# A change to a kernel

A Trainium2 kernel in raw Bass. Each change is traced through the code before it is run; then its result is given, and at the end why.

## The inputs

From the reference program:

~~~python
D_MODEL = 1024
BATCH = 1
SEQ = 256
DEPTH = 2
HEAD_DIM = 64
ROPE_THETA = 10000.0
RMS_EPS = 1e-6
N_BRANCH = 3
A_HEADS = 6
A_WIDTH = A_HEADS * HEAD_DIM
A_BLOCK = 256
A_TOPK = 3
A_QCHUNK = 32
B_HEADS = 6
B_WIDTH = B_HEADS * HEAD_DIM
B_KV_DIM = HEAD_DIM
B_TOPK = 256
B_IDX_HEADS = 4
B_IDX_DIM = HEAD_DIM
B_QCHUNK = 128
C_GROUPS = ((128, 1), (512, 4), (2048, 16))
C_SLOTS = 4
C_HEADS = C_SLOTS * len(C_GROUPS)
C_WIDTH = C_SLOTS * HEAD_DIM
C_BLOCK = 128
IN_SPLITS = (A_WIDTH, A_WIDTH, A_WIDTH, A_WIDTH,
             B_WIDTH, B_KV_DIM, B_KV_DIM, B_WIDTH, B_IDX_HEADS * B_IDX_DIM, B_IDX_DIM, B_IDX_HEADS,
             C_HEADS * HEAD_DIM, C_HEADS * HEAD_DIM, C_HEADS * HEAD_DIM, C_WIDTH,
             N_BRANCH * D_MODEL)
IN_WIDTH = sum(IN_SPLITS)
IN_OFFSETS = tuple(int(o) for o in np.cumsum(IN_SPLITS)[:-1])
CTX_LEN = 256
GRID_W = 64
N_MIXERS = 2
FFN_DIM = 2816
N_FOURIER_GROUPS = 4
FOURIER_GROUP_DIM = D_MODEL // N_FOURIER_GROUPS
N_MOD = 9
def setup_inputs(seed=0):
    out = dict(first_inputs(seed))
    for name, value in second_inputs(seed + 1).items():
        if name != "x":
            out[name + "_2"] = value
    return out
def setup_inputs(seed=0):
    import zlib
    import numpy as np
    out = dict(_drawn_inputs(seed))
    spreads = {}
    factors = {'norm_g': 3.55,
     'final_norm_g': 2.718,
     'ada_b_2': 3.807,
     'norm_g_2': 5.257,
     'final_g_2': 7.962,
     'four_b_2': 55.212}
    for name, (base, spread) in spreads.items():
        noise = np.random.default_rng([zlib.crc32(name.encode()), seed]).standard_normal(out[name].shape)
        drawn = base * np.exp(spread * noise) if base else spread * noise
        out[name] = jnp.asarray(drawn.astype(out[name].dtype))
    for name, factor in factors.items():
        out[name] = (out[name] * factor).astype(out[name].dtype)
    return out
~~~

## The kernel

This version passes the check below. Parts that the changes do not touch are left out, as marked.

~~~python
from contextlib import ExitStack, contextmanager
import numpy as np
import concourse.bass as bass
from concourse import mybir
F32 = mybir.dt.float32
F32R = mybir.dt.float32r
F16 = mybir.dt.float16
BF16 = mybir.dt.bfloat16
ACT = mybir.ActivationFunctionType
ALU = mybir.AluOpType
AX_X = mybir.AxisListType.X
P = 128
D = 1024
KT = D // P
T = 256
# ... lines 16 to 31 left out
LINE = 16
# ... lines 33 to 36 left out
WD = tuple((k * P, 0) for k in DOWN)
WD_LAST = tuple((k * P, LINE) for k in DOWN)
BINS = T + 1
EVEN, ODD = T // 2 + 1, T // 2 - 1
# ... lines 41 to 43 left out
UNSCALED = 2 * RING
RH = 4
RDV = 512
ADA = 9 * KT
HALF = KT // 2 * P
PAIRS = FT
CLASSIC = 2
NS = PAIRS - CLASSIC
# ... lines 52 to 65 left out
T_LOWS_BY_POOL = ((1, 0), (3, 0), (3, 1), (1, 1))
# ... lines 67 to 69 left out
QK, VN, GATE, MIXG, BR, OUT = 24, 12, 8, 24, 8, 8
# ... lines 71 to 73 left out
ADA_L = QK // 2
ADA_F = 40
ADA_H = LAYERS * ADA_L
# ... lines 77 to 79 left out
MASK = {("tri", 0): (0, 128), ("d4", 0): (128, 128), ("d16", 0): (256, 128),
# ... lines 81 to 136 left out
COLS = {}
# ... lines 138 to 153 left out
def turns(eng, count, *tallies):
    kept = [(t, t.base, t.n) for t, _ in tallies]
    with eng.Fori(0, count) as i:
# ... lines 157 to 162 left out
def program(nc, xT_d, cols_d, cond_d, ada_d, w1_d, wv_d, wu_d, wd_d, w2_d, rope_d, mask_d, ident_d, identb_d,
            dft_d, rope2_d, dist_d, mid_d, out_d):
    with ExitStack() as ctx:
# ... lines 166 to 235 left out
        y = a1("y", [P, TT, D])
        picked = a1("picked", [P, 3 * P], BF16)
        rope_rs = a1("rope_rs", [P, 2, T])
        ada = at("ada", [P, 2, D], F32, x_at + 4 * KT * T)
        ada_prod = at("ada_prod", [P, D], F32, sq_at)
# ... lines 241 to 269 left out
        mid_w = a3("mid_w", [P, D])
        mid_wh = a3("mid_w_high", [P, D], F32R)
        mid_wl = a3("mid_w_low", [P, D], F32R)
        middle = a3("middle", [P, 2 * EVEN])
        middle_hi = a3("middle_high", [P, 2 * EVEN], F32R)
        middle_lo = a3("middle_low", [P, 2 * EVEN], F32R)
# ... lines 276 to 285 left out
        fin = at("final", [P, TT, D], F32, h_at)
# ... lines 287 to 359 left out
        middle_copied = sem("middle_copied")
        mid_in = sem("mid_in")
        mid_high = sem("mid_high")
# ... lines 363 to 412 left out
        st_sum = sem("weight_sums_made")
# ... lines 414 to 472 left out
        def gated_tile(f):
            at_ = RDV * (f // 4) + T * (f % 2)
            return tuple(gated_both[:, 2 * part + f % 4 // 2, at_:at_ + T] for part in range(2))
# ... lines 476 to 488 left out
        def st_base(f):
            return 6 * NS * f
# ... lines 491 to 507 left out
        def _(e):
            xT = xT_d.rearrange("(k p) t -> p k t", p=P)
            e.dma_start(cols[:, :], cols_d).then_inc(cols_in, 16)
            def chunk(m, j, widths, src, row):
                e.wait_ge(lo_done, m + 1)
                at_ = sum(w for w, _ in widths[0:j]) if widths is WD else 0
                w = widths[j][0]
                e.dma_start(raw[:, j, 0:w], src[bass.ds(row, 1), :, at_:at_ + w].rearrange("a p n -> p (a n)"))\
                    .then_inc(landed[j], 16)
            def load(m0, n, widths, src, first):
                with e.Fori(0, n // RING) as i:
                    for j in range(RING):
                        chunk(m0 + RING * i + j, j, widths, src, first + (i if widths is WD else RING * i + j))
            def ada_row(r, slot):
                e.wait_ge(ada_done, r + 1)
                e.dma_start(ada[:, slot, :], ada_d[bass.ds(r, 1)].rearrange("a p n -> p (a n)"))\
                    .then_inc(ada_landed[slot], 16)
# ... lines 525 to 547 left out
            for L in range(LAYERS):
                m0, d0, _, _ = of_layer("qk", L)
                w0, r0 = per * L, ADA_L * L
# ... lines 551 to 554 left out
                            e.dma_start(x[:, 0, 2 * k:2 * k + 2, :], xT[:, 2 * k:2 * k + 2, 0:T]).then_inc(x_in[k], 16)
                if L:
                    e.wait_ge(ada_done, 2 + r0)
                e.dma_start(ada[:, :, :], cond_d).then_inc(cond_in, 16)
                if L == 0:
                    for dst, src in ((rope[:, :, :], rope_d.rearrange("p (a t) -> p a t", a=2)),
                                     (ident[:, :], ident_d), (identb[:, :], identb_d), (mask[:, :], mask_d)):
                        e.dma_start(dst, src).then_inc(consts_in, 16)
# ... lines 563 to 570 stand in the diff
                            e.wait_ge(c_silu, 2 * L + slot + 1)
                            ada_row(r0 + slot, slot)
                m1 = m0 + QK
# ... lines 574 to 581 stand in the diff
                load(m1 + VN, 2 * RING, W8, w1_d, w0 + QK)
                if L == LAYERS - 1:
                    e.wait_ge(ada_done, 2 + ADA_H)
                    e.dma_start(x[:, 1, :, :], xT[:, :, T:2 * T]).then_inc(context_in, 16)
                load(m1 + VN + 2 * RING, MIX + BR + OUT - 2 * RING, W8, w1_d, w0 + QK + 2 * RING)
            def unit(f, u, b, buffers):
                h = u // FFN_ROWS if isinstance(u, int) else 0
                e.wait_ge(ada2_done, UNIT_ROWS * f + u + 1)
# ... lines 590 to 592 left out
            def ffn(f):
# ... lines 594 to 596 left out
                if f == ADA_FFNS:
                    load(m1, 2 * NS, W8, wu_d, row0 + 2 * CLASSIC)
# ... lines 599 to 606 left out
                e.wait_ge(chunk_done, 1 + m0 + 2 * CLASSIC)
                for q in range(2):
                    unit(f, 2 + q, 2 + q, ada_up)
                def pair(n, par):
                    for j, ready, count in ((2 * par, lo_a12, NS * f + n - 1), (2 * par + 1, st_copy, 5 * (NS * f + n - 1))):
                        e.wait_ge(ready, count)
                        e.dma_start(raw[:, j, :], wu_d[bass.ds(row0 + 2 * CLASSIC + 2 * n + j % 2, 1), :, :]
                                    .rearrange("a p n -> p (a n)")).then_inc(landed[j], 16)
# ... lines 615 to 621 stand in the diff
                def down_load(o, j):
                    at_ = sum(w for w, _ in WD[0:j])
                    w = WD[j][0]
                    e.dma_start(raw[:, j, 0:w], wd_d[KT * f + o, :, at_:at_ + w]).then_inc(landed[j], 16)
                for j in range(RING):
                    p = NS * f + NS - 2 + j // 2
                    if j % 2 == 0:
                        e.wait_ge(lo_a12, p + 1)
# ... lines 630 to 646 left out
                                u += 1
                        if o + 2 < KT:
                            e.wait_ge(lo_done, d0 + RING * (o + 2) + j + 1)
                            down_load(o + 2, j)
            ffn(0)
            load(later["four"][0], RING, W8, w2_d, 0)
            e.wait_ge(chunk_done, 1 + later["down0"][0] + RING * KT - RING + 1)
            e.dma_start(dft[:, :, :], dft_d[:, 0:2 * BINS].rearrange("p (a t) -> p a t", a=2)).then_inc(tables_in, 16)
# ... lines 655 to 661 stand in the diff
            ffn(1)
            ffn(2)
            load(later["rq"][0], RING, W8, w2_d, KT)
            e.wait_ge(chunk_done, 1 + later["down2"][0] + RING * KT)
            e.dma_start(dist[:, :, :, :], dist_d.rearrange("p (a b t) -> p a b t", a=2, b=4)).then_inc(ret_tables_in, 16)
            e.dma_start(rope2[:, :, :], rope2_d.rearrange("p (a t) -> p a t", a=2)).then_inc(ret_tables_in, 16)
            load(later["rq"][0] + RING, 64 - RING, W8, w2_d, KT + RING)
            ffn(3)
            out_rows = out_d.rearrange("(a p) n -> p a n", p=P)
            for b in range(2):
                for tt, ready in ((0, rows_by_dve), (1, rows_by_act)):
                    part = slice(D // 2 * b, D // 2 * b + D // 2)
# ... lines 674 to 677 left out
        def _(e):
            n_sq, n_scaled, n_shifted = Tally(), Tally(), Tally()
            def split(lap, mm, c, width):
# ... lines 681 to 683 left out
                w, at_ = width
                e.activation(wh[:, c % RING, at_:at_ + w], raw[:, c % RING, 0:w], ACT.Copy).then_inc(hi_done, 1)
            def four_split(c):
                e.wait_ge(four_sum, c + 1)
                e.wait_ge(chunk_done, 1 + later["four"][0] + c - RING + 1)
                e.activation(wh[:, c % RING, 0:CW], four_sums(c), ACT.Copy).then_inc(hi_done, 1)
# ... lines 690 to 729 left out
            e.activation(spare[:, 5:6], eps[:, :], ACT.Copy).then_inc(emptied_a, 4)
            e.wait_ge(cols_in, 16)
            def plain_high(L, k):
                e.activation(hh[:, k, T:2 * T], xk(k, 1)[:, 0, :], ACT.Copy, scale=col("norm_g", L * KT + k))\
# ... lines 734 to 751 left out
            def std(bank):
                e.wait_ge(sq_summed, n_sq())
                e.activation(ps[:, bank, 0:T], ps[:, bank, 0:T], ACT.Sqrt, bias=eps[:, :], scale=1.0 / D)\
# ... lines 755 to 767 left out
            def turned_by_act(n):
# ... lines 769 to 771 left out
                e.activation(pq[:, b, tt, g, :], ps[:, n % 4, 0:BINS], ACT.Copy).then_inc(f1_by_act, 1)
# ... lines 773 to 801 left out
            for L in range(LAYERS):
# ... lines 803 to 805 left out
                def roots(k):
# ... lines 807 to 809 left out
                    e.activation(rs_token[:, :], ps[:, 6, 0:TT], ACT.Sqrt, bias=eps[:, :], scale=1.0 / D)
                    e.activation(ps[:, 7, 0:T], ps[:, 7, 0:T], ACT.Sqrt, bias=eps[:, :], scale=1.0 / D)\
# ... lines 812 to 828 left out
                for c in range(AHEAD, VN + AHEAD):
                    split(lap_of[0] + c // RING, m0 + c, c, WV[0] if c < VN else W8[0])
                    if 0 <= c - TILES_FROM < KT // 2:
                        for k in (2 * (c - TILES_FROM), 2 * (c - TILES_FROM) + 1):
                            e.wait_ge(scaled, n_scaled())
                            e.activation(hh[:, k, 0:T], ps[:, 6 + k % 2, 0:T], ACT.Copy).then_inc(norm_hi, 1)
# ... lines 835 to 865 left out
                for u in range(NU):
# ... lines 867 to 877 left out
                    e.activation(probT[u % 2][:, 0:w], ps[:, 3:5, :].rearrange("p a t -> p (a t)")[:, 0:w],
                                 ACT.Copy).then_inc(copied, 1)
# ... lines 880 to 885 left out
                e.activation(hh[:, f, T:2 * T], hn[:, YT_ORDER.index(f) % 2, 0:T], ACT.Copy).then_inc(norm_hi, 1)
                d0 = of_layer("br", L)[1]
                def merged_high(i, j):
                    e.wait_ge(emptied_d, 4 + d0 + RING * i + j + 1)
                    e.activation(flat(hh, RING * i + j, 0, T), hn[:, j % 2, 0:T], ACT.Copy).then_inc(norm_hi, 1)
                phase(laps("br"), W8, W8, merged_high)
                if L < LAYERS - 1:
                    d0 = of_layer("out", L)[1]
                    def next_high(k):
# ... lines 895 to 898 left out
                        e.activation(hh[:, k, T:2 * T], new, ACT.Copy, scale=col("norm_g", (L + 1) * KT + k))\
# ... lines 900 to 903 left out
                        e.activation(xk(k, 1)[:, 0, :], new, ACT.Copy).then_inc(x_copied, 1)
# ... lines 905 to 930 left out
            def up(f, all_split):
# ... lines 932 to 934 left out
                base, c0, p0 = st_base(f), 5 * NS * f, NS * f
                def lap(n):
                    return (m1 + 2 * n) // RING
                def high_of_raw(n, j, h, s, done):
                    e.wait_ge(landed[j], 16 * lap(n) + 16)
                    e.activation(half_slot(wh, s), raw_half(j, h), ACT.Copy).then_inc(done, 1)
# ... lines 941 to 944 left out
                def in_psum_and_high(c, at_c, source, s):
                    if not (isinstance(c, int) and c < 2):
                        e.wait_ge(lo_sum, c0 + c - 1)
                    e.activation(copy_bank(at_c), source, ACT.Copy)
                    e.activation(half_slot(wh, s), source, ACT.Copy).then_inc(st_copy, 1)
                def sum_high(n, par, which):
                    k = (2, 3, 1, 4).index(which)
                    e.wait_ge(st_sum, 4 * p0 + 4 * n + {3: 1, 1: 2, 2: 3, 4: 4}[which])
# ... lines 953 to 957 left out
                def t_highs(*which):
                    for i, part in which:
                        b = slice(2 * part, 2 * part + 2)
                        if i in (1, 3):
                            n = [x[0:2] for x in T_SUMS[f]].index((i, part))
                            e.wait_ge(t_summed_p, 4 * f + n + 1)
                            e.activation(th[i][:, b, :], t_sum[i][:, b, :], ACT.Copy).then_inc(t_high, 1)
                        else:
                            e.wait_ge(t_summed, 4 * f + T_LOWS_BY_DVE.index((i, part)) + 1)
                            e.activation(th[i][:, b, :], both(t_place(part, i), 2), ACT.Copy).then_inc(t_high, 1)
# ... lines 968 to 970 left out
                def keep_p1(par):
                    e.activation(p1s, ps[:, w_bank(par), 0:T], ACT.Copy).then_inc(p1_kept, 1)
                def keep_u2(n, par):
                    e.wait_ge(act_lat, 1 + p0 + n)
                    e.activation(u2s, ps[:, w_bank(par), 0:T], ACT.Copy).then_inc(u2_kept, 1)
                def keep_u4(par):
                    e.activation(u4s, ps[:, w_bank(par), 0:T], ACT.Copy).then_inc(u4_kept, 1)
# ... lines 978 to 985 left out
                def act_high(*tiles):
                    for t in tiles:
                        e.activation(ah[:, act_high_at(t), :], act[:, t, :], ACT.Copy).then_inc(tile_high, 1)
                def psum_and_high(*tiles):
                    for t in tiles:
                        k = LOW_BY_DVE.index(t)
                        if k < 2:
                            e.wait_ge(lo_sum, c0 + 5 * NS)
                        else:
                            e.wait_ge(tile_low_d, len(LOW_BY_DVE) * f + k - 1)
                        e.activation(copy_bank(k), act[:, t, :], ACT.Copy)
# ... lines 997 to 1061 left out
                with e.Fori(0, NS // 2 - 2) as i:
                    for par in (1, 0):
                        iteration(2 * i + 2 - par, par, True)
                iteration(NS - 3, 1, True, (0,))
                iteration(NS - 2, 0, False, (1,))
                def down_split(c):
                    e.wait_ge(landed[c], 16 * ((d0 + c) // RING) + 16)
                    w, at_ = WD[c]
                    e.activation(wh[:, c, at_:at_ + w], raw[:, c, 0:w], ACT.Copy).then_inc(hi_done, 1)
                n = NS - 1
                e.sem_inc(hi_done, 2 * NS)
                e.wait_ge(act_ctx, 1 + p0 + 4 - CLASSIC)
                e.wait_ge(st_copy, c0 + 5 * NS)
# ... lines 1075 to 1100 left out
                e.wait_ge(act_ctx, 1 + p0 + NS - 1)
                psum_and_high(20)
                e.wait_ge(act_ctx, 1 + p0 + NS)
# ... lines 1104 to 1129 left out
            def down(f, steps, after):
# ... lines 1131 to 1143 left out
                with e.Fori(1, n // RING - 2) as i:
# ... lines 1145 to 1172 left out
            up(0, n_split + 2 * KT)
            down(0, half_norms(0, 1, lambda k, q: flat(hf, k, T * q, T), normed, "four", WIDE, range(KT),
                               turned_between), WIDE)
            for n in (9, 11, 13, 15):
                turned_by_act(n)
            for n in range(8):
                b, g = divmod(n, 4)
# ... lines 1180 to 1192 stand in the diff
                e.wait_ge(emptied_d, 4 + later["four"][1] + o + 1)
                if o >= 2:
                    e.wait_ge(four_added, o - 1)
                e.activation(both(ps[:, 4 + o % 2, :], 2), xk(o, 2), ACT.Square).then_inc(four_squared, 1)
            shift = mod_shift(0, 6)
            def before_ffn1(k):
                if k == KT - 1:
# ... lines 1200 to 1241 left out
            def values_out(k):
# ... lines 1243 to 1248 left out
                for tt in range(2 * TT):
                    e.activation(vr[:, tt, RDV * g:RDV * g + RDV], ps[:, rv_bank(g) + tt, :], ACT.Copy, scale=-1.0 / RDV,
# ... lines 1251 to 1268 left out
            def head_high(h):
                for dv in range(4):
                    e.wait_ge(r_scaled, 4 * h + dv + 1)
                    e.activation(gated_tile(4 * h + dv)[0], yr[:, dv, :], ACT.Copy).then_inc(rhi, 1)
# ... lines 1273 to 1293 left out
            def mixed_tile(o):
                new = ps[:, ro_bank(o), 0:T]
                e.wait_ge(mixed_in, o + 1)
                e.activation(hh[:, o, 0:T], new, ACT.Copy, scale=gain[:, 5, o:o + 1, 0]).then_inc(norm_hi, 1)
# ... lines 1298 to 1300 left out
                e.activation(xk(o, 1)[:, 0, :], new, ACT.Copy).then_inc(mixed_copied, 1)
# ... lines 1302 to 1311 left out
            def gained(o):
                e.wait_ge(emptied_d, 4 + d0 + RING * o + RING)
                e.activation(xg[:, o, :], xk(o, 1)[:, 0, :], ACT.Copy, scale=col("final_g_2", o)).then_inc(x_gained, 1)
# ... lines 1315 to 1324 left out
            e.activation(rs[:, 0:TT], ps[:, 6:8, 0:1].rearrange("p a b -> p (a b)"), ACT.Sqrt, bias=eps[:, :],
                         scale=1.0 / D).then_inc(std_done, 1)
            e.wait_ge(root_inverse, 1)
            for b in range(2):
                e.wait_ge(x_turned, KT // 2 * b + KT // 2)
                e.activation(fin[:, 1, D // 2 * b:D // 2 * b + D // 2], ps[:, 4 + b, :], ACT.Copy, scale=rs[:, 1:2])\
                    .then_inc(rows_by_act, 1)
        @block.gpsimd
        def _(e):
# ... lines 1334 to 1342 left out
            def split(mm, c, width):
                e.wait_ge(hi_done, mm + 1)
                w, at_ = width
                e.tensor_tensor(wl[:, c % RING, at_:at_ + w], raw[:, c % RING, 0:w],
                                wh[:, c % RING, at_:at_ + w].bitcast(F32), ALU.subtract).then_inc(lo_done, 1)
# ... lines 1348 to 1367 left out
            for L in range(LAYERS):
# ... lines 1369 to 1372 left out
                def gated_low(f):
                    n = YT_ORDER.index(f)
                    e.wait_ge(norm_hi, n_nhi())
                    e.tensor_tensor(hl[:, f, T:2 * T], hn[:, n % 2, 0:T], hh[:, f, T:2 * T].bitcast(F32),
                                    ALU.subtract).then_inc(norm_split, 1)
# ... lines 1378 to 1401 left out
                def merged_low(i, j):
                    e.wait_ge(norm_hi, n_nhi())
                    e.tensor_tensor(flat(hl, RING * i + j, 0, T), hn[:, j % 2, 0:T],
                                    flat(hh, RING * i + j, 0, T).bitcast(F32), ALU.subtract)\
# ... lines 1406 to 1409 left out
            def strassen_up(f):
                m0 = later[f"up{f}"][0]
                m1, d0 = m0 + 2 * CLASSIC, later[f"down{f}"][0]
                p0 = NS * f
                def added(which, in0, in1, op):
                    e.tensor_tensor(sums[:, which - 1, :], in0, in1, op).then_inc(st_sum, 1)
                def low(s, j, h, done):
                    e.tensor_tensor(half_slot(wl, s), raw_half(j, h), half_slot(wh, s).bitcast(F32), ALU.subtract)\
# ... lines 1418 to 1421 left out
                def sum3(n, par):
# ... lines 1423 to 1425 left out
                    added(3, raw_half(2 * par, 0), raw_half(2 * par + 1, 0), ALU.subtract)
# ... lines 1427 to 1429 left out
                def sum2(n, par):
                    e.wait_ge(st_sum, 4 * (p0 + n) + 2)
                    added(2, sums[:, 0, :], raw_half(2 * par, 0), ALU.subtract)
                def sum4(n, par):
                    sum_free(n, 3)
                    e.wait_ge(st_sum, 4 * (p0 + n) + 3)
                    added(4, raw_half(2 * par, 1), sums[:, 1, :], ALU.subtract)
                def low_a11(n, par):
                    e.wait_ge(st_a11, p0 + n + 1)
                    low(AT_A11, 2 * par, 0, lo_a11)
                def low_a12(n, par):
                    e.wait_ge(st_a12, p0 + n + 1)
                    low(AT_A12, 2 * par, 1, lo_a12)
                def pair(n, par):
                    sum3(n, par)
                    sum1(n, par)
                    sum2(n, par)
                    low_a11(n, par)
                    sum4(n, par)
                    low_a12(n, par)
                def token_sum(i, part, ready):
                    k1, k2 = slice(2 * part, 2 * part + 2), slice(4 + 2 * part, 6 + 2 * part)
# ... lines 1452 to 1454 left out
                    e.tensor_tensor(t_sum[i][:, k1, :], in0, in1, ALU.subtract).then_inc(t_summed_p, 1)
                def token_low(i, part):
                    b = slice(2 * part, 2 * part + 2)
                    e.wait_ge(t_high, 8 * f + T_HIGHS.index((i, part)) + 1)
                    if i == 1:
                        e.wait_ge(t_summed, 4 * f + part + 1)
                    e.tensor_tensor(tl[i][:, b, :], t_sum[i][:, b, :], th[i][:, b, :].bitcast(F32), ALU.subtract)\
                        .then_inc(t_split_p, 1)
                split(m0 + AHEAD, AHEAD, WIDE[AHEAD])
                sum3(0, 0)
                sum1(0, 0)
                sum2(0, 0)
# ... lines 1467 to 1483 stand in the diff
                def tile_lows(*tiles):
                    for t in tiles:
                        e.wait_ge(tile_high, FT * f + t + 1)
                        e.tensor_tensor(al[:, t, :], act[:, t, :], ah[:, act_high_at(t), :].bitcast(F32), ALU.subtract)\
                            .then_inc(tile_low_p, 1)
                tile_lows(0, 1, 2, 3, 4, 6)
                e.sem_inc(lo_done, 2 * NS)
# ... lines 1491 to 1496 left out
            def ffn(f, halves, up, down, after):
                def act_low(i, j):
# ... lines 1499 to 1501 left out
                    e.tensor_tensor(flat(al, 2 * i + j // 2, 0, halves * T), hn[:, j // 2, 0:halves * T],
                                    flat(ah, 2 * i + j // 2, 0, halves * T).bitcast(F32), ALU.subtract)\
# ... lines 1504 to 1515 left out
            def four_weights(c):
# ... lines 1517 to 1522 left out
                e.tensor_tensor(both_halves[:, HALF:CW], raw_half(j, 0), raw_half(j, 1), ALU.subtract).then_inc(four_sum, 1)
            def four_low(c):
                e.wait_ge(hi_done, later["four"][0] + c + 1)
                e.tensor_tensor(wl[:, c % RING, 0:CW], four_sums(c), wh[:, c % RING, 0:CW].bitcast(F32), ALU.subtract)\
                    .then_inc(lo_done, 1)
            ffn(0, 2, WIDE, WD, WIDE)
            for c0 in (0, RING):
                for c in range(c0, c0 + RING):
# ... lines 1531 to 1544 stand in the diff
            ffn(1, 2, WIDE, WD, W8)
            ffn(2, 2, WIDE, WD, W8)
            phase(later["rq"], W8, WIDE)
            phase(later["rk"], WIDE, WIDE)
            phase(later["rv"], WIDE, W8)
            def head_low(h):
                for dv in range(4):
                    f = 4 * h + dv
                    high, low = gated_tile(f)
                    e.wait_ge(rhi, f + 1)
                    e.tensor_tensor(low, yr[:, dv, :], high.bitcast(F32), ALU.subtract).then_inc(rgn, 1)
# ... lines 1556 to 1565 left out
        def _(e):
# ... lines 1567 to 1580 left out
            def plain_low(L, k):
                e.wait_ge(norm_hi, 4 * KT * L + k + 1)
                e.scalar_tensor_tensor(out=hl[:, k, T:2 * T], in0=xk(k, 1)[:, 0, :], scalar=col("norm_g", L * KT + k),
                                       in1=hh[:, k, T:2 * T].bitcast(F32), op0=ALU.mult, op1=ALU.subtract)\
# ... lines 1585 to 1591 left out
            def first_low(c):
                e.wait_ge(hi_done, c + 1)
                e.wait_ge(lo_done, RING + c)
                here = slice(LINE, LINE + CW)
                e.tensor_tensor(wl[:, c, here], raw[:, c, :], wh[:, c, here].bitcast(F32), ALU.subtract)\
# ... lines 1597 to 1610 left out
            def rotate(bank, table, out1, out2, ready, count):
                pair = ps[:, bank:bank + 2, 0:T]
                cs, sn = (table[:, r:r + 1, :].broadcast_to([P, 2, T]) for r in range(2))
                e.tensor_tensor(both(tn[:, 0, :], 2), pair, cs, ALU.mult).then_inc(dve_step, 1)
                e.tensor_tensor(pair, pair, sn, ALU.mult).then_inc(dve_step, 1)
                own(2)
                e.tensor_tensor(out1, tn[:, 0, 0:T], ps[:, bank + 1, 0:T], ALU.subtract).then_inc(dve_step, 1)
# ... lines 1618 to 1644 left out
            def finish_row(l, row):
                r0, b0 = ADA * l + KT * row, COLS["ada_b"][0] + ADA * l + KT * row
                jn, kind = divmod(row, 3)
                for q in range(2):
                    e.tensor_tensor(mod[:, r0:r0 + KT, q], mod[:, r0:r0 + KT, q], cols[:, b0:b0 + KT], ALU.add)\
# ... lines 1650 to 1655 left out
                for q in range(2):
                    if kind == 1:
                        e.scalar_tensor_tensor(out=gain[:, 3 * l + jn, :, q], scalar=1.0, in0=mod[:, r0:r0 + KT, q],
                                               in1=cols[:, k0:k0 + KT], op0=ALU.add, op1=ALU.mult)\
                            .then_inc(dve_step, 1)
                    else:
                        e.tensor_scalar(gate[:, 3 * l + jn, :, q], mod[:, r0:r0 + KT, q],
# ... lines 1663 to 1678 left out
            def low_tile(k, q, shift_of):
                slot = SCALED_AT + n_high.n % 2
                e.wait_ge(norm_hi, n_hi0[0] + n_high() - n_high0[0])
                e.scalar_tensor_tensor(out=hl[:, k, T * q:T * q + T], in0=ps[:, slot, 0:T], scalar=shift_of(k, q),
                                       in1=hh[:, k, T * q:T * q + T].bitcast(F32), op0=ALU.add, op1=ALU.subtract)\
# ... lines 1684 to 1714 left out
            for L in range(LAYERS):
# ... lines 1716 to 1727 left out
                def modulate_pair(i, j):
                    modulate(ADA_L * L + 2 * i + j // 2, ADA_L // 2 * L + i, j // 2)
# ... lines 1730 to 1749 left out
                def normed_low(k):
                    e.wait_ge(norm_hi, h0 + k + 1)
                    e.tensor_tensor(hl[:, k, 0:T], ps[:, 6 + k % 2, 0:T], hh[:, k, 0:T].bitcast(F32), ALU.subtract)\
# ... lines 1753 to 1902 left out
                for k in range(OUT):
# ... lines 1904 to 1909 left out
                    e.scalar_tensor_tensor(out=hl[:, k, T:2 * T], in0=new, scalar=col("norm_g", (L + 1) * KT + k),
                                           in1=hh[:, k, T:2 * T].bitcast(F32), op0=ALU.mult, op1=ALU.subtract)\
# ... lines 1912 to 1939 left out
            e.tensor_scalar(tn[:, 0, 0:T], sums[:, 0:T], EPS / D, EPS * EPS, ALU.mult, ALU.add).then_inc(dve_step, 1)
            own(1)
            e.scalar_tensor_tensor(out=sums[:, T:2 * T], in0=sums[:, T:2 * T], scalar=1.0 / D, in1=tn[:, 0, 0:T],
# ... lines 1943 to 1949 left out
            def up(f):
                m0, d0, _, _ = later[f"up{f}"]
                m1 = m0 + 2 * CLASSIC
                base, c0, p0 = st_base(f), 5 * NS * f, NS * f
                def token_sum(i, part):
                    k1, k2 = slice(2 * part, 2 * part + 2), slice(4 + 2 * part, 6 + 2 * part)
# ... lines 1956 to 1964 left out
                    e.tensor_tensor(both(t_place(part, i), 2), in0, in1, ALU.subtract).then_inc(t_summed, 1)
                def token_low(i, part):
                    b = slice(2 * part, 2 * part + 2)
                    e.wait_ge(t_high, 8 * f + T_HIGHS.index((i, part)) + 1)
                    e.tensor_tensor(tl[i][:, b, :], both(t_place(part, i), 2), th[i][:, b, :].bitcast(F32), ALU.subtract)\
                        .then_inc(t_split, 1)
# ... lines 1971 to 1973 left out
                def low(c, at_c, s):
                    e.wait_ge(st_copy, c0 + c + 1)
                    e.tensor_tensor(half_slot(wl, s), copy_bank(at_c), half_slot(wh, s).bitcast(F32), ALU.subtract)\
                        .then_inc(lo_sum, 1)
                def low_s2(n, par):
                    low(5 * n, 5 * par, AT_S2)
                def low_s3(n, par):
                    low(5 * n + 1, 5 * par + 1, AT_S3)
                def low_s1(n, par):
                    low(5 * n + 2, 5 * par + 2, AT_S1)
                def low_s4(n, par):
                    low(5 * n + 3, 5 * par + 3, AT_S4)
                def low_a22(n, par):
                    low(5 * n + 4, 5 * par + 4, AT_A22)
# ... lines 1988 to 2013 left out
                def tile_lows(tiles):
                    for t in tiles:
                        e.wait_ge(tile_high, FT * f + t + 1)
                        e.tensor_tensor(al[:, t, :], copy_bank(LOW_BY_DVE.index(t)), ah[:, act_high_at(t), :].bitcast(F32),
                                        ALU.subtract).then_inc(tile_low_d, 1)
# ... lines 2019 to 2035 left out
                token_low(2, 0)
                token_low(2, 1)
                classic(0)
                token_low(4, 0)
                token_low(4, 1)
# ... lines 2041 to 2054 left out
                with e.Fori(0, NS // 2 - 1) as i:
# ... lines 2056 to 2059 left out
                n = NS - 1
                finish_pair(n - 1, 0)
                e.wait_ge(act_ctx, 1 + p0 + n)
                e.sem_inc(emptied_d, 2 * NS - RING)
                low_s4(n, 1)
                low_a22(n, 1)
                half_row(n, 1, NS // 2 - 1, 0)
                c22(n)
                half_row(n, 1, NS // 2 - 1, 1)
# ... lines 2069 to 2175 left out
            for n in range(8):
                b, g = divmod(n, 4)
                e.wait_ge(f2_high, 2 * n + 2)
                for (lo, w), to in zip(F2_PARTS, four_places(b)):
                    e.tensor_tensor(four_lo[:, g, to:to + w], ps[:, 4 + (n + (n >= 4)) % 4, lo:lo + w],
                                    four_hi[:, g, to:to + w].bitcast(F32), ALU.subtract).then_inc(f2_split, 1)
            e.tensor_scalar(minus_gate[:, :, :], gate[:, 1, :, :], -1.0, None, ALU.mult).then_inc(dve_step, 1)
            own(1)
            def four_out(o, bank, qs):
                rising, falling = slice(0, EVEN), slice(EVEN, T)
# ... lines 2186 to 2324 left out
            e.tensor_tensor(hl[:, :, T:T + 2], shift6, hh[:, :, T:T + 2].bitcast(F32), ALU.subtract)\
                .then_inc(shift_split, 1)
            for o in range(KT):
# ... lines 2328 to 2333 left out
                e.scalar_tensor_tensor(out=hl[:, o, 0:T], in0=new, scalar=gain[:, 5, o:o + 1, 0],
                                       in1=hh[:, o, 0:T].bitcast(F32), op0=ALU.mult, op1=ALU.subtract)\
# ... lines 2336 to 2374 left out
            def last_low(k):
                e.wait_ge(last_high, k + 1)
                e.scalar_tensor_tensor(out=last_h[1][:, k, :], in0=ps[:, 6 + k % 2, 0:T], scalar=mod_shift(1, 6)(k, 0),
                                       in1=last_h[0][:, k, :].bitcast(F32), op0=ALU.add, op1=ALU.subtract)\
# ... lines 2379 to 2409 left out
            for b in range(2):
                e.wait_ge(x_turned, KT // 2 * b + KT // 2)
                e.tensor_scalar(fin[:, 0, D // 2 * b:D // 2 * b + D // 2], ps[:, 2 + b, :], rs[:, 0:1], None, ALU.mult)\
                    .then_inc(rows_by_dve, 1)
        @block.tensor
        def _(e):
# ... lines 2416 to 2422 left out
            def products(bank, j, tiles, k0, move, lo, n, first, last, ready=None, to=0, line=None):
# ... lines 2424 to 2426 left out
                for t in tiles:
                    w = slice(t * P + line, t * P + line + P)
# ... lines 2429 to 2431 left out
                    hi, low = mh[:, k, lo:lo + n], ml[:, k, lo:lo + n]
                    e.matmul(ps[:, bank, to:to + n], wh[:, j, w], hi, start=(first and t == tiles[0]), stop=False)
                    e.matmul(ps[:, bank, to:to + n], wh[:, j, w], low, start=False, stop=False)
                    end = e.matmul(ps[:, bank, to:to + n], wl[:, j, w], hi, start=False,
# ... lines 2436 to 2438 left out
            def one(bank, j, t, k, lo, n, first, last, line, to=None):
                w = slice(t * P + line, t * P + line + P)
                to = lo if to is None else to
                out, hi, low = ps[:, bank, to:to + n], hh[:, k, lo:lo + n], hl[:, k, lo:lo + n]
                e.matmul(out, wh[:, j, w], hi, start=first, stop=False)
                e.matmul(out, wh[:, j, w], low, start=False, stop=False)
                return e.matmul(out, wl[:, j, w], hi, start=False, stop=last)
# ... lines 2446 to 2456 left out
            def plain(base, cols_n, freed, lo=0, ready=None, banks=range(RING)):
                m0, d0, a0, n = base
                e.sem_inc(passed, 1)
                with e.Fori(0, n // RING) as i:
# ... lines 2461 to 2466 left out
            def natural(j, c, width, bank, tts, first, last, at_=0):
                for tt in range(tts):
                    for t in range(2):
                        tok = slice(at_ + P * tt, at_ + P * tt + P)
                        w = slice(t * width, t * width + width)
# ... lines 2472 to 2479 left out
            for L in range(LAYERS):
# ... lines 2481 to 2495 left out
                with e.Fori(0, n // RING - 1) as i:
# ... lines 2497 to 2519 left out
                for g in range(VG):
                    if g == 2:
                        e.wait_ge(ada_done, 2 + ADA_L * (L + 1))
# ... lines 2523 to 2538 left out
                def score_pair(u):
# ... lines 2540 to 2564 left out
                    else:
                        assert (even[0], odd[0]) == (1, 0)
                        at_ = MASK["w128", 1][0]
                        e.matmul(ps[:, 0, :], identb[:, :], mask[:, at_:at_ + 512], start=True, stop=False)
                        e.matmul(ps[:, 1, 0:2 * P], identb[:, :], mask[:, at_ + 512:at_ + 768], start=True, stop=False)
# ... lines 2570 to 2630 left out
                with e.Fori(0, n // RING) as i:
# ... lines 2632 to 2683 left out
            def up(f, begun=3):
# ... lines 2685 to 2689 left out
                p0, c0 = NS * f, 5 * NS * f
                def half(bank, s, move, k0, lo, first):
                    mh, ml = move
                    out = ps[:, bank, 0:T]
                    for t in range(KT // 2):
                        at_ = LINE + HALF * (s % 2) + P * t
                        high, low = wh[:, s // 2, at_:at_ + P], wl[:, s // 2, at_:at_ + P]
                        hi, lo_ = mh[:, k0 + t, lo:lo + T], ml[:, k0 + t, lo:lo + T]
                        e.matmul(out, high, hi, start=(first and t == 0), stop=False, skip_group_check=not first)
                        e.matmul(out, high, lo_, start=False, stop=False, skip_group_check=not first)
                        end = e.matmul(out, low, hi, start=False, stop=(t == KT // 2 - 1), skip_group_check=not first)
# ... lines 2701 to 2748 left out
                with e.Fori(0, NS // 2 - 1) as i:
                    for par in (1, 0):
                        iteration(2 * i + 2 - par, par)
                n = NS - 1
# ... lines 2753 to 2758 left out
            def down_loop(f, w, pairs):
                m0, d0, a0, n = later[f"down{f}"]
                e.wait_ge(emptied_d, 4 + d0 - 2)
                with e.Fori(0, pairs) as i:
# ... lines 2763 to 2765 left out
            def down_chunk(f, m0, d0, c0, j, bank, lo, w, line=0):
# ... lines 2767 to 2773 left out
                for t in range(DOWN[j]):
# ... lines 2775 to 2780 left out
                    here = slice(t * P + line, t * P + line + P)
                    hi, low = ah[:, act_high_at(k), lo:lo + w], al[:, k, lo:lo + w]
                    e.matmul(out, wh[:, j, here], hi, start=(k == 0), stop=False)
                    e.matmul(out, wh[:, j, here], low, start=False, stop=False)
                    end = e.matmul(out, wl[:, j, here], hi, start=False, stop=(k == FT - 1))
                return end
            def down(f):
# ... lines 2788 to 2791 left out
                with e.Fori(1, KT // 2 - 1) as i:
# ... lines 2793 to 2845 left out
                    end = e.matmul(ps[:, n % 4, 0:BINS], hf[:, 2 * g + kk, tok:tok + P], dft[:, kk, :], start=(kk == 0),
                                   stop=(kk == 1))
                end.then_inc(f1_done, 1)
            def turned_ready(n):
                e.wait_ge(f1_by_dve, sum(m <= n for m in TURNED_BY_DVE))
                e.wait_ge(f1_by_act, sum(m <= n for m in TURNED_BY_ACT))
            turned_ready(7)
            for u, (b, g) in enumerate(((0, 0), (0, 1), (0, 2), (0, 3), (None, None), (1, 0), (1, 1), (1, 2), (1, 3))):
# ... lines 2854 to 2860 stand in the diff
                if b is None:
                    for b in range(2):
                        for tt in range(TT):
                            end = e.matmul(bank[0:4, T * b:T * b + EVEN], pq[:, b, tt, :, T], dftn[:, tt, 0, 0:EVEN],
                                           start=(tt == 0), stop=(tt == TT - 1))
                else:
                    for part, lo, n in ((0, 0, EVEN), (1, EVEN, T // 2)):
                        for tt in range(TT):
# ... lines 2869 to 2871 left out
            def even_sums(bank, o, bs, ready=False):
                j, at_ = o % RING, (0, EVEN - 1)[bs[0]]
                n = 2 * EVEN if len(bs) == 2 else EVEN + 1
                to = ps[:, bank, 0:n]
                for g in range(4):
                    if ready:
                        e.wait_ge(f2_split, 8 + 2 * g + 2)
                    w = slice(g * P, g * P + P)
                    hi, low = (t[:, g, at_:at_ + n] for t in (four_hi, four_lo))
                    e.matmul(to, wh[:, j, w], hi, start=(g == 0), stop=False)
                    e.matmul(to, wh[:, j, w], low, start=False, stop=False)
# ... lines 2883 to 2892 stand in the diff
                to = ps[:, bank, lo:lo + n]
                for g in range(4):
                    w = slice(HALF + g * P, HALF + g * P + P)
                    hi, low = (t[:, g, at_:at_ + n] for t in (four_hi, four_lo))
                    e.matmul(to, wh[:, j, w], hi, start=(g == 0), stop=False)
                    e.matmul(to, wh[:, j, w], low, start=False, stop=False)
                    end = e.matmul(to, wl[:, j, w], hi, start=False, stop=(g == 3))
                return end
# ... lines 2901 to 3014 left out
            def gated_products(j, fs, ready=False, bank=6):
                for f in fs:
                    if ready:
                        e.wait_ge(rgn, f + 1)
                    w = slice(f % KT * P + LINE, f % KT * P + LINE + P)
# ... lines 3020 to 3041 left out
            with e.Fori(0, n // RING - 2) as i:
# ... lines 3043 to 3067 left out
            at_ = UNSCALED + RING
            with e.Fori(0, (n - at_) // RING) as i:
                for j in range(RING):
                    e.wait_ge(lo_done, RING + m0 + at_ + RING * i + j + 1)
                    e.wait_ge(emptied_d, d0 + at_ + RING * i + j - j % 2 + 2)
# ... lines 3073 to 3101 left out
def tables():
    f32 = np.float32
# ... lines 3104 to 3106 left out
    rope = np.concatenate([np.tile(cos, (4, 1)), np.tile(sin, (4, 1))], 1).astype(f32)
# ... lines 3108 to 3111 left out
    mask = np.zeros((P, MASKW), f32)
# ... lines 3113 to 3117 left out
    bins = np.concatenate([c[:, 0:P], 0 * s[:, 0:1], s[:, 1:P], c[:, P:P + 1]], 1)
    by_feature = bins.reshape(2, P, BINS).transpose(1, 0, 2).reshape(P, -1)
    by_token = (np.stack([c, -s], 1) / T).reshape(TT, P, 2, T).transpose(1, 0, 2, 3).reshape(P, -1)
    dft = np.concatenate([by_feature, by_token], 1).astype(f32)
# ... lines 3122 to 3125 left out
    ang2 = np.concatenate([row[:, None] * inv2, col[:, None] * inv2], 1).astype(f32)
    rope2 = np.concatenate([np.cos(ang2).T, np.sin(ang2).T], 1).astype(f32)
    j, q = np.arange(T)[:, None], np.arange(T)[None, :]
    fwd = np.concatenate([np.maximum(q - j, 0), q - j + T], 0).astype(f32)
    bwd = np.concatenate([np.maximum(j - q, 0), T - q + j], 0).astype(f32)
# ... lines 3131 to 3134 left out
def kernel(x, norm_g, w_in, w_br_a, w_br_b, w_br_c, w_out, final_norm_g, c_2, ctx_2, c_ctx_2, ada_w_2, ada_b_2,
           norm_g_2, final_g_2, ffn_w_gate_2, ffn_w_up_2, ffn_w_down_2, four_w_2, four_b_2, ret_w_in_2,
# ... lines 3137 to 3141 left out
    xT = np.concatenate([x[0].transpose(1, 0), ctx_2[0].transpose(1, 0)], 1)
    decay = np.broadcast_to(ret_decay_2.reshape(1, 8), (P, 8))
    cond = np.broadcast_to(np.stack([c_2[0], c_ctx_2])[None], (P, 2, D))
    cols = np.concatenate([rows(norm_g), rows(final_norm_g), rows(norm_g_2), rows(final_g_2),
                           rows(ada_b_2), decay], 1)
    ada = np.concatenate([w.transpose(1, 0).reshape(ADA, P, D) for w in ada_w_2], 0)
# ... lines 3148 to 3161 left out
    for l in range(LAYERS):
        branch = np.concatenate([w_br_a[l], w_br_b[l], w_br_c[l]], 0)
        w1 += [tiles(w_in[l][:, qk_cols]), tiles(w_in[l][:, g_cols]), tiles(branch), tiles(w_out[l])]
        padded = np.concatenate([w_in[l][:, v_cols[0]], np.zeros((D, 4), np.float32), w_in[l][:, v_cols[1]]], 1)
        wv.append(natural_chunks(padded, VW))
    w1, wv = np.concatenate(w1, 0), np.concatenate(wv, 0)
    wu, wd = [], []
    for l in range(LAYERS):
        for f in range(2):
            both = np.stack([tiles(ffn_w_gate_2[l, f]), tiles(ffn_w_up_2[l, f])], 1)
            wu.append(both.reshape(2 * FT, P, CW))
            wd.append(tiles(ffn_w_down_2[l, f]))
    wu, wd = np.concatenate(wu, 0), np.concatenate(wd, 0)
    ret = ret_w_in_2[0]
    ro = tiles(ret_w_out_2[0]).reshape(KT, P, 2, CW).transpose(0, 2, 1, 3).reshape(2 * KT, P, CW)
    mirrored = [P] + list(range(T - 1, P, -1))
# ... lines 3178 to 3184 stand in the diff
    given = [("xT", xT), ("cols", cols), ("cond", cond), ("ada", ada), ("w1", w1), ("wv", wv), ("wu", wu), ("wd", wd), ("w2", w2),
             ("rope", rope), ("mask", mask.astype(ml_dtypes.bfloat16)), ("ident", np.eye(P, dtype=np.float32)),
             ("identb", np.eye(P, dtype=ml_dtypes.bfloat16)), ("dft", dft), ("rope2", rope2), ("dist", dist),
             ("mid", mid)]
    nc = _bacc.Bacc("TRN2", target_bir_lowering=False, num_devices=1)
    arrays, args = {}, []
    for name, a in given:
        a = np.ascontiguousarray(a)
        arrays[f"in_{name}_dram"] = a
        args.append(nc.dram_tensor(f"in_{name}_dram", a.shape, _mybir.dt.from_np(a.dtype), kind="ExternalInput").ap())
    args.append(nc.dram_tensor("out_0_dram", (T, D), F32, kind="ExternalOutput").ap())
    program(nc, *args)
    r = _run(nc, [arrays], core_ids=[0])
    return r.results[0]["out_0_dram"].reshape(1, T, D)
~~~

## The check

Each version is built for the chip and then run in the instruction-level simulator with its race detector on. The run must end, and the outputs must be finite and agree with the reference within bounds. A version can fail by a data race, a semaphore race, a deadlock, NaN or inf, wrong values, a read of memory that it has not written, or a refusal by the build. The simulator fills memory that was never written with NaN and refuses most reads of bytes that still belong to an earlier tile.

## Change 1, to the kernel above

~~~diff
--- before.py
+++ after.py
@@ -563,8 +563,10 @@
                 for i in range(1, QK // RING):
                     for j in range(RING):
                         chunk(m0 + RING * i + j, j, W8, w1_d, w0 + RING * i + j)
-                        if j % 2 and i > 1:
-                            ada_row(r0 + 2 * (i - 1) + j // 2, j // 2)
+                        if j == 2 and i > 1:
+                            ada_row(r0 + 2 * (i - 1), 0)
+                        if j == 0 and i > 2:
+                            ada_row(r0 + 2 * (i - 2) + 1, 1)
                         heads_behind(d0, RING * i + j)
                     if i == 1:
                         for slot in range(2):
@@ -574,8 +576,12 @@
                 for i in range(VN // RING):
                     for j in range(RING):
                         chunk(m1 + RING * i + j, j, WV, wv_d, VN * L + RING * i + j)
-                        if i == 0 and j % 2:
-                            ada_row(r0 + ADA_L - 2 + j // 2, j // 2)
+                        if (i, j) == (0, 0):
+                            ada_row(r0 + ADA_L - 3, 1)
+                        if (i, j) == (0, 2):
+                            ada_row(r0 + ADA_L - 2, 0)
+                        if (i, j) == (1, 0):
+                            ada_row(r0 + ADA_L - 1, 1)
                         heads_behind(d0, QK + RING * i + j)
                 for c in range(QK + VN, QK + VN + 3):
                     heads_behind(d0, c)
@@ -615,7 +621,10 @@
                     for q in range(2):
                         unit(f, 2 * n + q, 2 * par + q, ada_up)
                 e.wait_ge(st_sum, 4 * NS * f + 4)
-                with e.Fori(1, NS // 2) as i:
+                pair(2, 0)
+                e.wait_ge(st_sum, 4 * NS * f + 8)
+                pair(3, 1)
+                with e.Fori(2, NS // 2) as i:
                     for par in range(2):
                         pair(2 * i + par, par)
                 d0 = later[f"down{f}"][0]
@@ -655,7 +664,7 @@
             e.dma_start(dftn[:, :, :, :], dft_d[:, 2 * BINS:2 * BINS + 4 * T].rearrange("p (a b t) -> p a b t", a=TT, b=2))\
                 .then_inc(tables_in, 16)
             e.wait_ge(chunk_done, 1 + later["down0"][0] + RING * KT)
-            e.dma_start(mid_w[0:5, :], mid_d).then_inc(mid_in, 16)
+            e.dma_start(mid_w[:, :], mid_d).then_inc(mid_in, 16)
             for c in range(RING, KT):
                 e.wait_ge(four_sum, c - RING + 1)
                 e.dma_start(raw[:, c % RING, 0:CW], w2_d[c]).then_inc(landed[c % RING], 16)
@@ -1180,13 +1189,13 @@
                 e.wait_ge(f2_done, n + 1 + (n >= 4))
                 if n == 3:
                     e.wait_ge(mid_in, 16)
-                    e.activation(mid_wh[0:5, :], mid_w[0:5, :], ACT.Copy).then_inc(mid_high, 1)
+                    e.activation(mid_wh[:, :], mid_w[:, :], ACT.Copy).then_inc(mid_high, 1)
                 if n == 4:
-                    e.wait_ge(middle_copied, 1)
+                    e.wait_ge(middle_copied, 2)
                     e.activation(both(middle[0:4, :], 2), both(ps[0:4, 4, :], 2)[:, :, 0:EVEN], ACT.Copy)\
                         .then_inc(middle_copied, 1)
-                    e.wait_ge(middle_copied, 2)
-                    e.activation(middle_hi[0:5, :], middle[0:5, :], ACT.Copy).then_inc(mid_high, 1)
+                    e.wait_ge(middle_copied, 3)
+                    e.activation(middle_hi[:, :], middle[:, :], ACT.Copy).then_inc(mid_high, 1)
                 for (lo, w), to in zip(F2_PARTS, four_places(b)):
                     e.activation(four_hi[:, g, to:to + w], ps[:, 4 + (n + (n >= 4)) % 4, lo:lo + w], ACT.Copy)                        .then_inc(f2_high, 1)
             def four_square(o):
@@ -1467,17 +1476,16 @@
                 for i, part, ready in T_SUMS[f]:
                     token_sum(i, part, ready)
                 low_a11(0, 0)
-                token_low(*T_LOWS_BY_POOL[0])
                 low_a12(0, 0)
-                for i, part in T_LOWS_BY_POOL[1:]:
+                for i, part in T_LOWS_BY_POOL:
                     token_low(i, part)
                 sum4(0, 0)
                 sum3(1, 1)
                 low_a11(1, 1)
                 sum1(1, 1)
                 sum2(1, 1)
+                low_a12(1, 1)
                 sum4(1, 1)
-                low_a12(1, 1)
                 with e.Fori(1, NS // 2) as i:
                     for par in range(2):
                         pair(2 * i + par, par)
@@ -1531,14 +1539,16 @@
                     four_weights(c)
                 if c0:
                     e.wait_ge(mid_high, 1)
-                    e.tensor_tensor(mid_wl[0:5, :], mid_w[0:5, :], mid_wh[0:5, :].bitcast(F32), ALU.subtract)\
+                    e.tensor_tensor(mid_wl[:, :], mid_w[:, :], mid_wh[:, :].bitcast(F32), ALU.subtract)\
                         .then_inc(mid_split, 1)
                     e.wait_ge(mid_high, 2)
-                    e.tensor_tensor(middle_lo[0:5, :], middle[0:5, :], middle_hi[0:5, :].bitcast(F32), ALU.subtract)\
+                    e.tensor_tensor(middle_lo[:, :], middle[:, :], middle_hi[:, :].bitcast(F32), ALU.subtract)\
                         .then_inc(mid_split, 1)
                 for c in range(c0, c0 + RING):
                     four_low(c)
                 if c0 == 0:
+                    e.memset(middle[:, :], 0.0).then_inc(middle_copied, 1)
+                    e.wait_ge(middle_copied, 1)
                     e.memset(middle[0:5, :], 1.0).then_inc(middle_copied, 1)
             for c in range(AHEAD):
                 split(later["up1"][0] + c, c, W8[0])
@@ -2854,7 +2864,7 @@
                 if u == 4:
                     turned_ready(15)
                 if u == 8:
-                    e.wait_ge(middle_copied, 2)
+                    e.wait_ge(middle_copied, 3)
                 elif u >= 4:
                     e.wait_ge(f2_split, 2 * u - 6)
                 bank = ps[:, 4 + u % 4, :]
@@ -2883,10 +2893,10 @@
                     e.matmul(to, wl[:, j, w], hi, start=False, stop=False)
                 if o == 0:
                     e.wait_ge(mid_split, 2)
-                w, hi, low = slice(P * o, P * o + P), middle_hi[0:5, at_:at_ + n], middle_lo[0:5, at_:at_ + n]
-                e.matmul(to, mid_wh[0:5, w], hi, start=False, stop=False)
-                e.matmul(to, mid_wh[0:5, w], low, start=False, stop=False)
-                return e.matmul(to, mid_wl[0:5, w], hi, start=False, stop=True)
+                w, hi, low = slice(P * o, P * o + P), middle_hi[:, at_:at_ + n], middle_lo[:, at_:at_ + n]
+                e.matmul(to, mid_wh[:, w], hi, start=False, stop=False)
+                e.matmul(to, mid_wh[:, w], low, start=False, stop=False)
+                return e.matmul(to, mid_wl[:, w], hi, start=False, stop=True)
             def odd_sums(bank, o, bs):
                 j, at_ = o % RING, 2 * EVEN + (0, ODD - 1)[bs[0]]
                 n, lo = (2 * ODD, 2 * EVEN) if len(bs) == 2 else (ODD + 1, EVEN + 1)
@@ -3178,7 +3188,7 @@
     four_rows = [T * g + f for half in (list(range(P)), mirrored) for g in range(D // T) for f in half]
     four = four_w_2[0][four_rows].copy()
     four[D // 2::P] = 0.0
-    mid = np.concatenate([four_w_2[0][P::T], four_b_2[0:1]], 0)
+    mid = np.concatenate([four_w_2[0][P::T], four_b_2[0:1], np.zeros((P - 5, D), np.float32)], 0)
     w2 = np.concatenate([tiles(four), tiles(ret[:, 0:D]), tiles(ret[:, D:2 * D]),
                          natural_chunks(ret[:, 2 * D:4 * D], RDV), tiles(ret[:, 4 * D:6 * D]), ro], 0)
     rope, mask, dft, rope2, dist = tables()
~~~

### Trace

1. Hunks in order.
 - Sync queue, qk laps: `ada_row` moves from odd `j` to `j == 2` (slot 0) and `j == 0` of the next lap (slot 1).
 - Sync queue, V laps: the last three rows go to (0,0), (0,2) and (1,0).
 - Sync queue, `ffn`: `pair(2, 0)` and `pair(3, 1)` are peeled, with a new wait on `st_sum` between them.
 - Sync queue: the `mid_w` DMA covers all partitions.
 - ACT: `mid_wh` and `middle_hi` use all partitions; the `middle_copied` waits become 2 and 3.
 - Pool: `token_low` (1,0) goes after `low_a12(0, 0)`, and `low_a12(1, 1)` goes before `sum4(1, 1)`.
 - Pool: the `mid` subtractions use all partitions; a zero memset of `middle` is added with one increment and one wait.
 - PE: wait 3 at `u == 8`; middle matmuls contract over 128 rows.
 - Host: `mid` is padded to P rows.

2. Are all ada rows still loaded once, in order, into the right slot? `j // 2` choosing slots 0 and 1 implies RING = 4, so i runs 1 to 5. ADA_L = 12. Rows 0 and 1 go out at i = 1. At i = 2, j = 2: row 2, slot 0. At i = 3: j = 0 gives row 2*1+1 = 3, slot 1; j = 2 gives row 4. At i = 5: row 7, then row 8. V laps: row 9 slot 1, row 10 slot 0, row 11 slot 1. Rows 0 to 11 appear once each, with slot equal to parity, in ascending order.

3. Is the slot free at each load? `e.wait_ge(ada_done, r + 1)` still guards each row. The PE wait `2 + ADA_L * (L + 1)` for all rows done shows an offset of 2, so r + 1 means r - 1 rows done, that is through row r - 2, the slot's former tenant. The order of rows is unchanged, so every row carries the right guard.

4. Can the later issue close a cycle? Rows 2 to 11 each move by one chunk. Row 3 now follows chunk 12, whose `lo_done` wait of m + 1, read with the offset RING seen in `e.wait_ge(lo_done, RING + c)`, asks for the split of chunk 8. That split needs the weight slot of chunk 4 free. Row 11 follows V chunk 4, which asks only for V chunk 0 to be split; the PE wait at `g == 2` comes after the first two V groups. The one other gate is `heads_behind`: row 3 now also stands behind `heads_behind(d0, 11)`. Its body is left out, as is the order in which DVE calls `modulate_pair` relative to heads. No printed line closes a cycle; a residual hang risk stays here.

5. Peeled pairs: PAIRS = FT. The host's `wu` and the constants give FFN_DIM 2816 / 128 = 22, so NS = 20. Old loop: pairs 2 to 19. New: 2, 3, then `Fori(2, 10)` gives 4 to 19. The parities agree. In `unit`, `u` is now a Python int for 4 to 7, so `h = u // FFN_ROWS`. The definition of FFN_ROWS is left out, but the loop treats u up to 39 as h = 0, and `ADA_F = 40` fits that; u = 4 to 7 should give 0 too.

6. Does the Pool reordering let a DMA overwrite raw halves still being read? `pair(3, 1)` refills slots 2 and 3 once `lo_a12` reaches NS*f + 2 and `st_copy` reaches 5*(NS*f + 2). With `low_a12(1, 1)` now ahead of `sum4(1, 1)`, `lo_a12` no longer covers `added(4, raw_half(2 * par, 1), ...)`. The new wait `4 * NS * f + 8` is the fourth sum of pair 1, so it covers exactly that read. Pair 2 keeps its wait of +4, needed because `low_a12(0, 0)` precedes `sum4(0, 0)`. From pair 2 on, `pair` has `sum4` before `low_a12`, so loads for n = 4 onward are covered by `lo_a12`. The printed increments of `st_sum` come from Pool's `added`.

7. Can Pool now wait for ACT while ACT waits for Pool? `low_a12(1, 1)` needs `st_a12` at p0 + 2; `sum4(1, 1)` comes next. A cycle needs ACT to reach `sum_high` of sum 4 for pair 1 before making A12 of pair 1. ACT's `iteration` is left out. For pair 0 the former code already had A12 before sum 4, which requires ACT to make it in that order there. The sync wait of +8 comes after `pair(2, 0)` loads are issued, so it withholds only pair 3 and later, which `sum4(1, 1)` does not need. Nothing printed closes a cycle.

8. `token_low` (1,0) after `low_a12(0, 0)`: the list order, and hence the order of `t_split_p` increments, is unchanged. `low_a12` needs only ACT's high half of raw data of pair 0. A dependence of that half on a token low would have to lie in left-out lines.

9. `middle_copied`: zero memset gives 1; Pool waits 1, because Q7 cores are not ordered against each other, as the Trainium skill states for consecutive Pool instructions; the ones memset over rows 0 to 4 gives 2. ACT waits 2, copies rows 0 to 3 and reaches 3, then waits 3 before `middle_hi`. Increments are serial, so no wait is met by a different one. PE at `u == 8` reuses bank 4 + 8 % 4 = 4, read by that copy; its wait is 3, so the bank is free.

10. Are all 128 rows written before being read? `mid_w[:, :]` is filled by DMA from a (128, 1024) array: 4 strided rows, 1 bias row, 123 zero rows. `mid_wh` is written from it after `mid_in`, `mid_wl` after `mid_high` 1. `middle` rows 5 to 127 are zero, row 4 is one, rows 0 to 3 copied. `middle_hi` and `middle_lo` follow, `mid_split` 2 gates PE. Extra products are 0 * 0, so the values are unchanged.

11. Space and legality: `mid_w`, `mid_wh`, `middle` and their partners were already allocated `[P, ...]`, so byte columns do not grow. All start at partition 0; both matmul operands have 128 partitions. The DRAM tensor takes its shape from the padded array, so shapes match. The float32 zeros keep the dtype.

12. The forecast is a pass. The riskiest new access is the reload of raw slots 2 and 3 for pair 3 after the Pool swap, closed by `e.wait_ge(st_sum, 4 * NS * f + 8)`. What remains is a possible hang from the later `ada_row` behind unseen `heads_behind`, or from ACT's unseen order.

Verdict before the run: it passes the check (chance of passing: 77 in 100).

### Result

The version passed the check.

## Why change 1 passed

A near version failed with a data race:

~~~text
RaceCondition: Single-core race (core 0)
WRITE(raw_53) without proper synchronization with prior op READ(raw_53) which is Pool instruction #250, but this WRITE is only synchronized with Pool instructions through #249. The current op is SDMA packets on HWDGE queue of SP (qSPDynamicHW) engines 0,1,2,3,4,5,6,7,8,9,10,11,12,13,14,15 (#325 on engine 0).
Prior Instruction I-6211 :  PL TensorTensor wait:S[weight_sums_made]>=7 out=[dt.float32@weight_sums_112_set+1536:[[2048, 128], [1, 512]]] in=[dt.float32@raw_53_set+2560:[[4096, 128], [1, 512]], dt.float32@weight_sums_112_set+512:[[2048, 128], [1, 512]]] op=AluOpType.subtract  update:S[weight_sums_made]++1
[cut]
~~~

From that version to this one:

~~~diff
--- before.py
+++ after.py
@@ -622,5 +622,8 @@
                         unit(f, 2 * n + q, 2 * par + q, ada_up)
                 e.wait_ge(st_sum, 4 * NS * f + 4)
-                with e.Fori(1, NS // 2) as i:
+                pair(2, 0)
+                e.wait_ge(st_sum, 4 * NS * f + 8)
+                pair(3, 1)
+                with e.Fori(2, NS // 2) as i:
                     for par in range(2):
                         pair(2 * i + par, par)
~~~

The weakest place is the reload of raw slot 2 for pair 3. In this version Pool runs `low_a12(1, 1)` before `sum4(1, 1)`, so `lo_a12` at 2 no longer shows that sum 4 has read `raw_half(2 * par, 1)`. `pair(3, 1)` waits only for `lo_a12` at NS*f + 2 before writing that slot. The line that keeps it right is `e.wait_ge(st_sum, 4 * NS * f + 8)`: the eighth sum of that `f` is sum 4 of pair 1.

The near version lacks that line and keeps `with e.Fori(1, NS // 2) as i:` after the wait for 4. Its message fits with f = 0. The prior read I-6211 waits for `weight_sums_made` >= 7, which is 4 * 1 + 3, takes the raw buffer at element 2560 (slot 2 of 1024, second half), and writes the fourth sum at 1536. The write is ordered only through Pool #249, likely `low_a12(1, 1)`, while the read is #250. The write is likely the slot 2 load of `pair(3, 1)`.

The rule, from the code and the message, is that a DMA refill of a buffer that compute instructions read needs a wait that covers the last reader on each engine. In the kernel before the change, `sum4(1, 1)` came ahead of `low_a12(1, 1)`, so `lo_a12` covered it.

The trace in hindsight. The forecast was right. Step 6 decided it and named the very read and the line that the near version's message confirms.

Step 9 is false in its reason, "because Q7 cores are not ordered against each other": both memsets of `middle` start at partition 0, so rows 0 to 4 belong to core 0 in both, and the hazard between different cores does not arise there. The order of the two memsets and the counts 1, 2 and 3 still hold.

Steps 4, 7 and 8 rested on left-out lines (`heads_behind`, ACT's `iteration`, the makers of the high halves), and step 5 guessed FFN_ROWS. The pass settles their doubts about a hang or a wrong row in the simulator; on a chip this was not run.

To carry over. When two operations that read one buffer swap places on an engine, check every refill that waits on the semaphore of the operation that was formerly last: the refill now needs a wait that covers the new last reader.
